# A change to a kernel

A Trainium2 kernel in raw Bass. Each change is traced through the code before it is run; then its result is given, and at the end why.

## The inputs

From the reference program:

~~~python
D_MODEL = 1024
BATCH = 1
SEQ = 1024
DEPTH = 2
DEC_BATCH = 8
DEC_SEQ = 8
PAST_LEN = 1024
PAGE_SIZE = 128
RWKV_HEADS = 12
RWKV_HS = 64
W_RWKV = RWKV_HEADS * RWKV_HS
LORA_W = 64
LORA_A = 64
LORA_V = 32
LNX_EPS = 64e-5
SHIFT_FIRST = 3 * W_RWKV + LORA_W + LORA_A
SHIFT_REST = SHIFT_FIRST + LORA_V
DIFF_HEADS = 6
DIFF_HD = 64
W_DIFF = DIFF_HEADS * 2 * DIFF_HD
MEM_TOKENS = 256
MEM_HEADS = 4
MEM_HD = 64
W_MEM = MEM_HEADS * MEM_HD
MIX = W_RWKV + W_MEM
ROPE_THETA = 10000.0
Q_BLOCK = 128
NORM_EPS = 1e-6
NEG_INF = -1e30
kernel_name = "yoco_rwkv7_diffattn_mem_decoder_step"
~~~

The reference program's inputs, by name, type and shape:

~~~text
x_prompt: float32 [1, 1024, 1024]
x_sample: float32 [8, 8, 1024]
mem_prompt: float32 [1, 256, 1024]
state_wkv: float32 [1, 8, 12, 64, 64]
state_shift: float32 [1, 8, 1024]
cache_k: float32 [80, 128, 6, 2, 64]
cache_v: float32 [80, 128, 6, 128]
cache_mem_k: float32 [2, 8, 256, 4, 64]
cache_mem_v: float32 [2, 8, 256, 4, 64]
page_table: int32 [8, 8]
norm_g: float32 [2, 1024]
a_w_in_first: float32 [1024, 3712]
a_mu_first: float32 [2432]
a_w_in_rest: float32 [0, 1024, 3744]
a_mu_rest: float32 [0, 2464]
a_w0: float32 [1, 768]
a_w_up: float32 [1, 64, 768]
a_a0: float32 [1, 768]
a_a_up: float32 [1, 64, 768]
a_v0: float32 [0, 768]
a_v_up: float32 [0, 32, 768]
a_k_k: float32 [1, 768]
a_k_a: float32 [1, 768]
a_r_k: float32 [1, 768]
a_lnx_g: float32 [1, 768]
a_lnx_b: float32 [1, 768]
kv_norm_g: float32 [1024]
kv_w: float32 [1024, 1536]
kv_k_g: float32 [64]
b_w_in: float32 [1, 1024, 2048]
b_q_g: float32 [1, 64]
b_lam: float32 [1, 4, 64]
b_subln_g: float32 [1, 128]
mem_norm_g: float32 [2, 1024]
mem_w_kv: float32 [2, 1024, 512]
mem_k_g: float32 [2, 64]
mem_q_g: float32 [2, 64]
w_out: float32 [2, 1024, 1024]
~~~

## The kernel

This version passes the check below. Parts that the changes do not touch are left out, as marked.

~~~python
import math
from contextlib import ExitStack
import numpy as np
import concourse.bass as bass
from concourse import mybir
F32 = mybir.dt.float32
I32 = mybir.dt.int32
ALU = mybir.AluOpType
ACT = mybir.ActivationFunctionType
X = mybir.AxisListType.X
P = 128
D = 1024
KC = D // P
SEQ = 1024
NT = SEQ // P
B = 8
TS = 8
NS = B * TS
# ... lines 19 to 22 left out
HS = 64
# ... lines 24 to 31 left out
NEG = -1e30
LAM_INIT = 0.8 - 0.6 * math.exp(-0.3)
LEAD = 220
# ... lines 35 to 40 stand in the diff
    out = []
    def put(name, a):
        nonlocal at
        a = np.asarray(a, np.float32).reshape(a.shape[0], -1)
        full = np.zeros((P, a.shape[1]), np.float32)
        full[:a.shape[0]] = a
        parts[name] = (at, a.shape[1])
        at += a.shape[1]
        out.append(full)
    s_, t_ = t[:, None], t[None, :]
    put("ident", np.eye(P))
    put("headsum", s_ // HS == t_ // HS)
    early = at
    h_, c64 = t[:, None] % HS, t[None, :HS]
    strict, incl = (h_ < c64), (h_ <= c64)
# ... lines 56 to 65 stand in the diff
    put("keep", np.broadcast_to(keep, (P, TT)))
    put("ownseq", h_ // TS == np.arange(B)[None, :])
    own_cols = (np.arange(B)[:, None] == (np.arange(NS) // TS)[None, :])
    put("owncols", np.broadcast_to(own_cols[None], (P, B, NS)))
# ... lines 70 to 77 left out
    half = 32
# ... lines 79 to 130 left out
    def sb(self, name, shape, dt=F32):
        return self.ctx.enter_context(self.nc.sbuf_tensor(f"{self.name}_{name}", shape, dt))
# ... lines 133 to 141 left out
def bcast(ap, shape):
    return ap.broadcast_to(shape)
# ... lines 144 to 161 left out
    at, w = _VEC[name]
    return vecs[:, at:at + w] if i is None else vecs[:, at + i:at + i + 1]
def row(rows, name, a=0, b=None):
    at, w = _ROW[name]
    return rows[:, at + a:at + (w if b is None else b)]
def const_view(const, name):
    part, at, w = _AT[name]
    return const[part][:, at:at + w]
# ... lines 170 to 175 left out
def front(nc, i, mem, base, vecs, eps, masks, rows, x_sb, xT, wide, bank, omu, lora, up, rw_w, mkT, mv, spare, spare2, out_k, out_v, shifts):
    FIRST = 5
    GROUPED = [range(0, FIRST), range(FIRST, NTILE)]
    with Stage(nc, "front") as st:
# ... lines 180 to 195 left out
        prev = spare[:, :, :].rearrange("p k t -> p (k t)")[:, 0:SEQ + 1]
# ... lines 197 to 200 left out
        (base_loaded, vecs_loaded, g_loaded, kgain_loaded, lw_loaded, late_loaded, cleared, mrstd_ready, mxh_ready,
         mem_turned, mxT_ready, mxg0_ready, mxg1_ready, kv_mm, ksq_ready, kss_ready, krstd_ready, kn_ready, v_ready, kn_turned,
         mkT_ready, rstd_ready, xn_ready, turned, act_out, dve_out, lora_mm, scaled, mixed, dve_chain, act_chain) = st.sems(
# ... lines 204 to 208 left out
        last = NS + B
        ident = const_view([base], "ident")
# ... lines 211 to 213 left out
        def _(sp):
# ... lines 215 to 224 left out
            sp.dma_start(x_sb[NS:last, NT, :], i["shift"]).then_inc(x_loaded[NT], 16)
# ... lines 226 to 251 left out
        def _(pe):
            def turns(tiles):
                for n in tiles:
                    pe.wait_ge(xn_ready, n + 1)
                    r = last if n == NT else P
                    for half in range(2):
# ... lines 258 to 263 left out
                        mm.then_inc(turned, 1)
# ... lines 265 to 302 left out
        def _(act):
# ... lines 304 to 314 left out
            def out(n):
                act.wait_ge(turned, 2 * n + 1)
# ... lines 317 to 379 left out
        def _(dve):
# ... lines 381 to 385 left out
            def out(n):
                dve.wait_ge(turned, 2 * n + 2)
# ... lines 388 to 390 left out
            def sums(layer):
                for n in range(2):
# ... lines 393 to 395 left out
                    nc.vector.tensor_reduce(kss[:, layer, n, :], ksq[:, n, :].rearrange("p (h d) -> p h d", h=4), X,
                                            ALU.add).then_inc(kss_ready, 1)
# ... lines 398 to 436 left out
            for j, (a, b) in enumerate(COLS):
# ... lines 438 to 442 left out
                if j == 2:
                    ins = nc.vector.scalar_tensor_tensor(out=lora[:, SEQ:TT].rearrange("p (b t) -> p b t", b=B),
                                                         in0=ps[:, SEQ - a:TT - a].rearrange("p (b t) -> p b t", b=B), scalar=omu_,
                                                         in1=prev_s[:, :, 0:TS], op0=ALU.mult, op1=ALU.add)
                ins.then_inc(mixed, 1)
CH = 64
# ... lines 449 to 455 stand in the diff
PARTS = [(i, k) for i, name in enumerate(PIECES) for k in range(KC if name[0] in "KRVG" else 1)]
SLOTS = 3 * NPC
# ... lines 458 to 475 left out
def rwkv_pairs(nc, w_in, state_d, new_state_p, new_state_s, const, vecs, rows, omu, xT, wide, bank, lora, up, w, mq, y_m, y_last, y_d):
    ident = const_view(const, "ident")
    headsum = const_view(const, "headsum")
# ... lines 479 to 484 stand in the diff
        beT, kaT = [st.sb(n, [P, TT]) for n in ("beT", "kaT")]
        sig = st.sb("sig", [P, TT])
        dinv = st.sb("dinv", [P, TT])
        dec = st.sb("dec", [P, NPC, CH + 1])
        dec_s = st.sb("dec_s", [P, B, TS + 1])
# ... lines 490 to 496 stand in the diff
        v_tok = st.sb("v_tok", [P, NCHUNK, HS])
        o_all = st.sb("o_all", [P, NCHUNK, HS])
        ov = st.sb("ov", [P, 2, NCHUNK, HS])
        xs = st.sb("xs", [P, 2, HS])
        xsc = st.sb("xsc", [P, HS])
        r_sb, sa_sb, rs_sb, sas_sb, out_p = [st.sb(n, [P, HS]) for n in ("r_sb", "sa_sb", "rs_sb", "sas_sb", "out_p")]
# ... lines 503 to 506 left out
        pc = st.sb("pc", [P, 2, NPC + B])
        stat = st.sb("stat", [P, 4, NCHUNK])
# ... lines 509 to 527 stand in the diff
        block = st.block()
        NG = GROUPS + 1
# ... lines 530 to 536 stand in the diff
            a, b = COL3[int(PIECES[i][1])]
            if PIECES[i][0] in "WAH":
                b = min(b, TT)
# ... lines 540 to 544 left out
        def chunks(t):
            return t[:, 0:SEQ].rearrange("p (n t) -> p n t", t=CH)
        def samples(t):
            return t[:, SEQ:TT].rearrange("p (b t) -> p b t", t=TS)
# ... lines 549 to 558 stand in the diff
            return k - (NG if STEPS[k][0] <= 2 else GROUPS)
        @block.sync
        def _(sp):
            for q in range(PAIRS):
                for i, job in enumerate(JOBS):
# ... lines 564 to 578 left out
        def _(pool):
            link = Chain(pool, pool_chain)
            def normalize(p):
# ... lines 582 to 590 left out
                nc.gpsimd.tensor_tensor(o_all[:, :, :], o_all[:, :, :], ov[:, p % 2], ALU.add).then_inc(on_ready, 1)
# ... lines 592 to 605 left out
        def _(pe):
            def turned(out, src, d):
                return pe.matmul(out, src, ident[d, d], start=True, stop=True)
# ... lines 609 to 618 left out
            def projection_part(q, x):
# ... lines 620 to 631 left out
                elif kind == "H":
                    pe.wait_ge(sq_ready, q + 1)
                    pe.matmul(out, headsum, kkT[:, a:b], start=True, stop=True).then_inc(piece_done, 1)
# ... lines 635 to 659 left out
            def fill(q, slot):
                if q < PAIRS:
                    for x in FILL[slot]:
                        projection_part(q, x)
                else:
                    for x in TFILL[slot]:
                        tail_part(x)
            def decay_products(p, f):
                b = (7 + f) % 8
                if 1 <= f < 8:
                    pe.wait_ge(tok_ready, 7 * p + f)
                if f == 7:
                    pe.wait_ge(ov_ready, p + 1)
                if f == 8:
                    pe.wait_ge(am_ready, NFILL * p + 1)
                for n in range(2 * f, min(2 * f + 2, NCHUNK)):
                    for i, src in enumerate((beT, kaT)):
                        for d in half:
                            at = n % 2 * 4 * CH + i * 2 * CH
# ... lines 679 to 690 stand in the diff
                else:
                    pe.wait_ge(y_gated, 3 * p + part)
                for n in range(8 * part, min(8 * part + 8, NCHUNK)):
                    for d in half:
                        mm = turned(bank[d, gated_bank(p, part), n % 8 * CH:(n % 8 + 1) * CH], o_all[d, n, :], d)
                mm.then_inc(y_turned, 1)
            def middle(p):
# ... lines 698 to 701 left out
                for c, src in enumerate((vT, beT, kaT)):
                    if c == 1:
                        pe.wait_ge(prep_ready, p + 1)
                    if c == 2:
                        pe.wait_ge(gate_read, 3 * (p + 1))
                    for part in range(2):
# ... lines 708 to 711 left out
                        mm.then_inc(tok_turned, 1)
# ... lines 713 to 715 left out
                for n in range(NCHUNK):
                    for hh, d in enumerate(half):
                        mm = pe.matmul(bank[d, 6, 3 * CH + n:3 * CH + n + 1], prT[d, n * CH:(n + 1) * CH], headsum[d, hh * HS:hh * HS + 1],
                                       start=True, stop=True)
                mm.then_inc(tok_turned, 1)
# ... lines 721 to 764 stand in the diff
                    for b in range(B):
                        for d in half:
                            mm = turned(bank[d, 2, b * HS:(b + 1) * HS], s0[d, b, :], d)
                    mm.then_inc(s0_turned, 1)
                if n == 3:
# ... lines 770 to 773 left out
                            pe.matmul(bank[d, 2, 0:HS], masked[d, 0, b, :], s1[d, b, :], start=(b == 0), stop=False)
                    for d in half:
                        mm = pe.matmul(bank[d, 2, 0:HS], am[d, NPC, 2, :], v_tok[d, NPC, :], start=False, stop=True)
# ... lines 777 to 784 stand in the diff
                    for b in range(B):
                        for d in half:
                            pe.matmul(bank[d, 2, 2 * HS:3 * HS], masked[d, 1, b, :], s1[d, b, :], start=(b == 0), stop=False)
                    for d in half:
                        pe.matmul(bank[d, 2, 2 * HS:3 * HS], am[d, NPC, 1, :], sas_sb[d, :], start=False, stop=False)
# ... lines 790 to 805 left out
            def recurrence(p):
                for n in range(NPC):
# ... lines 808 to 810 left out
                    if n >= 1:
                        pe.wait_ge(x_ready, NPC * p + n)
                        for d in half:
                            mm = pe.matmul(bank[d, 0, 0:HS], arT[d, p % 2, n, 0, :], x[d, :], start=False, stop=True)
                    mm.then_inc(r_mm, 1)
# ... lines 816 to 819 left out
                        pe.matmul(bank[d, 3, 0:HS], tok[d, 1, n, :], v_tok[d, n, :], start=True, stop=False)
                    for d in half:
                        pe.matmul(bank[d, 1, at:at + HS], am[d, n, 3, :], v_tok[d, n, :], start=True, stop=False)
# ... lines 823 to 833 stand in the diff
                        mm = pe.matmul(bank[d, 3, 0:HS], tok[d, 0, n, :], sa_sb[d, :], start=False, stop=True)
                    mm.then_inc(y_mm, 1)
                    for d in half:
                        mm = pe.matmul(bank[d, 1, at:at + HS], am[d, n, 1, :], sa_sb[d, :], start=False, stop=True)
# ... lines 838 to 841 left out
                pe.wait_ge(x_ready, NPC * (p + 1))
# ... lines 843 to 856 left out
        def _(act):
# ... lines 858 to 894 left out
            def feed(q, n):
# ... lines 896 to 911 left out
                if n == 4:
                    act.wait_ge(mix_read, 9 * q + 3)
                    nc.scalar.activation(kkT, kT[:, :], ACT.Square, scale=vec(vecs, "k_k", q)).then_inc(sq_ready, 1)
# ... lines 915 to 917 left out
                if n == 8:
                    act.wait_ge(cum_ready, q + 1)
                    nc.scalar.activation(dec[:, :, 1:CH + 1], chunks(cum), ACT.Exp, scale=-W_GATE)
                    nc.scalar.activation(dec_s[:, :, 1:TS + 1], samples(cum), ACT.Exp, scale=-W_GATE)
                    nc.scalar.activation(dinv[:, :], cum[:, :], ACT.Exp, scale=W_GATE).then_inc(dec_ready, 1)
                if n == 11:
                    act.wait_ge(h_read, 3 * (q + 1))
                    nc.scalar.activation(rnT[:, :], rnT[:, :], ACT.Ln).then_inc(rn_ln, 1)
                if n == 12:
                    act.wait_ge(rn_ln, q + 1)
                    nc.scalar.activation(rnT[:, :], rnT[:, :], ACT.Exp, scale=-0.5).then_inc(rn_ready, 1)
# ... lines 929 to 934 left out
            for p in range(PAIRS):
                for c in range(3):
                    for part in range(2):
                        act.wait_ge(tok_turned, 7 * p + 2 * c + part + 1)
                        dst = v_tok if c == 0 else tok[:, c - 1]
                        nc.scalar.copy(dst[:, 8 * part:8 * part + 8, :].rearrange("p n i -> p (n i)"), bank[:, 2 * c + part, :]).then_inc(tok_ready, 1)
                act.wait_ge(tok_turned, 7 * (p + 1))
# ... lines 942 to 954 stand in the diff
                    if n == 2:
                        act.wait_ge(s0_turned, p + 1)
                        nc.scalar.copy(s1[:, :, :].rearrange("p b i -> p (b i)"), bank[:, 2, :]).then_inc(s0_ready, 1)
                    if n == 4:
                        act.wait_ge(rs_mm, p + 1)
                        nc.scalar.copy(rs_sb[:, :], bank[:, 2, 0:HS]).then_inc(rs_ready, 1)
                    if n == 8:
                        act.wait_ge(o_mm, 2 * p + 1)
                        nc.scalar.copy(o_all[:, 0:8, :].rearrange("p n i -> p (n i)"), bank[:, 1, :]).then_inc(o_ready, 1)
                        act.wait_ge(os_mm, p + 1)
                        nc.scalar.copy(o_all[:, NPC, :], bank[:, 2, 2 * HS:3 * HS]).then_inc(o_ready, 1)
                    if n == 12:
# ... lines 967 to 969 left out
                        nc.scalar.copy(out_s[:, :, :].rearrange("p b i -> p (b i)"), bank[:, 2, :]).then_inc(st_ready, 1)
                    feed(p + 1, n)
                act.wait_ge(o_mm, 2 * (p + 1))
                nc.scalar.copy(o_all[:, 8:16, :].rearrange("p n i -> p (n i)"), bank[:, 1, :]).then_inc(o_ready, 1)
                act.wait_ge(x_turned, p + 1)
                nc.scalar.copy(out_p[:, :], bank[:, 0, 4 * HS:5 * HS]).then_inc(st_ready, 1)
# ... lines 976 to 978 left out
            for i in range(len(TAIL) - 3, len(TAIL)):
                tail_read(i)
# ... lines 981 to 986 stand in the diff
            nc.vector.tensor_scalar(hv[:, 2, :], vec(vecs, "k_a"), -0.5, 1.0, ALU.mult, ALU.add)
            nc.vector.tensor_scalar(hv[:, 3, :], vec(vecs, "k_a"), 0.5, None, ALU.mult)
# ... lines 989 to 1004 left out
            def tail_read(i):
# ... lines 1006 to 1010 left out
                elif kind == "E":
# ... lines 1012 to 1017 left out
                    nc.vector.scalar_tensor_tensor(out=y_m[:, c, a:b], in0=y_m[:, c, a:b], scalar=1.0, in1=ps,
                                                   op0=ALU.add, op1=ALU.mult).then_inc(tail_gate, 1)
            def feed(q, n):
# ... lines 1021 to 1026 left out
                for i in ended(n):
# ... lines 1028 to 1034 left out
                    elif kind == "G":
                        e = min(b, TT)
                        dve.wait_ge(g_tanh, 3 * q + int(PIECES[i][1]) + 1)
                        nc.vector.scalar_tensor_tensor(out=gT[q % 2][:, a:e], in0=gT[q % 2][:, a:e], scalar=1.0, in1=ps[:, 0:e - a],
                                                       op0=ALU.add, op1=ALU.mult).then_inc(gate_read, 1)
                if n == 7:
                    dve.wait_ge(sig_ready, q + 1)
                    nc.vector.tensor_tensor_scan(cum[:, :], const_view(const, "keep"), sig[:, :], 0.0, ALU.mult, ALU.add).then_inc(cum_ready, 1)
                if n == 9:
                    dve.wait_ge(dec_ready, q + 1)
# ... lines 1045 to 1053 left out
                if n == 13:
                    link(nc.vector.scalar_tensor_tensor(out=prT[:, :], in0=rT[:, :], scalar=vec(vecs, "r_k", q), in1=kaT[:, :],
                                                        op0=ALU.mult, op1=ALU.mult))
                    dve.wait_ge(rn_ready, q + 1)
# ... lines 1058 to 1066 left out
                if n == 15:
                    nc.vector.tensor_tensor(kaT[:, :], kaT[:, :], dinv[:, :], ALU.mult)
                    nc.vector.scalar_tensor_tensor(out=beT[:, :], in0=beT[:, :], scalar=0.5, in1=dinv[:, :], op0=ALU.mult,
                                                   op1=ALU.mult).then_inc(prep_ready, 1)
# ... lines 1071 to 1074 left out
            def variances(p):
                dve.wait_ge(oc_ready, p + 1)
                nc.vector.tensor_reduce(stat[:, 1, :], o_sq, X, ALU.add).then_inc(var_ready, 1)
            def gated(p, part):
                a, b = 512 * part, min(512 * part + 512, TT)
                g = gT[p % 2][:, a:b]
# ... lines 1081 to 1091 stand in the diff
                if p >= 1:
                    means(p - 1)
                for f in range(NFILL):
                    dve.wait_ge(am_mm, NFILL * p + f + 1)
# ... lines 1096 to 1100 left out
                    else:
                        ins = nc.vector.tensor_tensor(am[:, NPC, :, :].rearrange("p a t -> p (a t)"), bank[:, b, 0:4 * CH],
                                                      const_view(const, "mask4s"), ALU.mult)
                    ins.then_inc(am_ready, 1)
                    if f == 5:
# ... lines 1106 to 1114 stand in the diff
                    steps = [(k, g) for k, (lv, g) in enumerate(STEPS) if lv == lev]
# ... lines 1116 to 1131 stand in the diff
                        link(nc.vector.tensor_scalar(xsc[:, :], xs[:, n % 2, :], pc[:, p % 2, n:n + 1], None, ALU.mult))
                    dve.wait_ge(sa_mm, NPC * p + n + 1)
                    nc.vector.tensor_copy(sa_sb[:, :], bank[:, 0, HS:2 * HS]).then_inc(sa_ready, 1)
                    dve.wait_ge(y_mm, NPC * p + n + 1)
# ... lines 1136 to 1169 left out
class MemoryQueries:
    JOBS = [("q", 0), ("q", 1), ("g", 0), ("s", 0), ("s", 1), ("g", 1)]
# ... lines 1172 to 1174 left out
    def begin(self, st):
        self.sq = st.sb("mq_sq", [P, 2, TT])
        self.w_loaded = [st.sem(f"mq_w_loaded{n}") for n in range(4)]
        (self.gained, self.ready, self.q_read, self.s_read, self.g_read, self.tanh_ready, self.sq_ready, self.rn_ready,
         self.done) = st.sems("mq_gained mq_ready q_read s_read g_read tanh_ready mq_sq_ready rn_ready done")
    def psum(self, m):
        at = (LEAD, 1536 + LEAD)[m % 2]
# ... lines 1182 to 1186 left out
    def pool(self, pool):
        for n in range(4):
            pool.wait_ge(self.w_loaded[n], 16)
            self.nc.gpsimd.tensor_tensor(self.w[n], self.w[n], bcast(self.gain.unsqueeze(2), [P, KC, P]), ALU.mult).then_inc(self.gained, 1)
    def pe(self, pe, m):
        kind, c = self.JOBS[m]
        if m >= 2:
            before, cc = self.JOBS[m - 2]
            pe.wait_ge({"q": self.q_read, "s": self.s_read, "g": self.g_read}[before], cc + 1)
# ... lines 1196 to 1206 left out
    def act(self, act, m):
# ... lines 1208 to 1217 left out
        if c == 1:
            act.wait_ge(self.s_read, 2)
            for cc in range(2):
                nc.scalar.activation(sq[:, cc, :], sq[:, cc, :], ACT.Exp, scale=-0.5).then_inc(self.rn_ready, 1)
        nc.scalar.activation(self.gates[c], self.psum(m), ACT.Tanh, scale=0.5).then_inc(self.tanh_ready, 1)
    def dve(self, dve, m):
# ... lines 1224 to 1228 left out
        elif kind == "g":
            if c == 1:
                for cc in range(2):
                    dve.wait_ge(self.rn_ready, cc + 1)
# ... lines 1233 to 1236 left out
            nc.vector.scalar_tensor_tensor(out=g, in0=g, scalar=1.0, in1=self.psum(m), op0=ALU.add, op1=ALU.mult).then_inc(self.g_read, 1)
POINTS = 3 * NT + 4
class FirstSums:
    def __init__(self, nc, w_d, w, ys, y_d, y_r, h, h_load, bank):
        self.nc, self.w_d, self.w, self.ys, self.y_d, self.y_r, self.h, self.h_load, self.bank = nc, w_d, w, ys, y_d, y_r, h, h_load, bank
# ... lines 1242 to 1288 left out
    def dve(self, dve, point):
        for x in self.share[point]:
# ... lines 1291 to 1298 left out
            self.nc.vector.tensor_tensor(hh, hh, self.bank[0:r, 5 + 2 * (u % 2), :], ALU.add).then_inc(self.added, 1)
class PromptGates:
    def __init__(self, nc, w_d, chunks, w, gain, xT, gates, bank):
        self.nc, self.w_d, self.chunks, self.w, self.gain, self.xT, self.gates, self.bank = nc, w_d, chunks, w, gain, xT, gates, bank
        last = len(chunks) - 2
# ... lines 1304 to 1347 left out
    def dve(self, dve, point):
        for x in self.share[point]:
            u, k = self.parts[x]
            if k == KC - 1:
# ... lines 1352 to 1354 left out
                self.nc.vector.scalar_tensor_tensor(out=g, in0=g, scalar=1.0, in1=ps, op0=ALU.add, op1=ALU.mult).then_inc(self.read, 1)
def memory_attention(nc, name, layer, mqT, mkT, mv, cmk, cmv, gates, const, ones, bank, between, scratch=None, ahead=()):
    ident = const_view(const, "ident")
    SC = HS ** -0.5
    with Stage(nc, name) as st:
        both = st.sb("both", [P, 4096])
# ... lines 1361 to 1401 left out
        def _(pe):
# ... lines 1403 to 1443 left out
            for b in range(B):
# ... lines 1445 to 1450 left out
                mm.then_inc(turned, 1)
# ... lines 1452 to 1486 left out
        def _(act):
            def turned_out(n, part):
                act.wait_ge(w_turned, 2 * n + part + 1)
                nc.scalar.copy(pT[:, n % 2, 4 * part:4 * part + 4, :].rearrange("p i t -> p (i t)"), bank[:, 4, :]).then_inc(pT_ready, 1)
# ... lines 1491 to 1507 left out
            for b in range(B):
                act.wait_ge(turned, b + 1)
                nc.scalar.copy(kT[:, b, :, :].rearrange("p c t -> p (c t)"), bank[:, b % 2, :]).then_inc(kT_ready, 1)
# ... lines 1511 to 1513 left out
            nc.scalar.copy(bc[:, :], bank[:, 0, 0:256]).then_inc(bc_ready, 1)
# ... lines 1515 to 1519 left out
        def _(dve):
# ... lines 1521 to 1533 left out
            def gated(n):
                dve.wait_ge(o_mm, n + 1)
                y = gates[:, :, n * P:(n + 1) * P]
                nc.vector.scalar_tensor_tensor(out=y, in0=bank[:, 6, 0:2 * P].rearrange("p (c t) -> p c t", c=2),
                                               scalar=0.5, in1=y, op0=ALU.mult, op1=ALU.mult).then_inc(y_ready, 1)
# ... lines 1539 to 1568 left out
            nc.vector.tensor_reduce(red[:, :].rearrange("p (b c) -> p b c", b=B), ps_[:, :, :, :].rearrange("p b k c -> p b c k"), X,
                                    ALU.add).then_inc(sum_ready, 1)
# ... lines 1571 to 1581 left out
def last_sums_and_norm(nc, name, w, ys, h, xT, bank, ident, h_store, next_w, next_src, next_gain):
# ... lines 1583 to 1585 left out
    with Stage(nc, name) as st:
# ... lines 1587 to 1590 left out
        cleared, unit_mm, added, rstd_ready, xn_ready, turned, act_out, dve_out, next_loaded, act_chain, stored = st.sems(
# ... lines 1592 to 1608 left out
        def _(pe):
# ... lines 1610 to 1620 left out
            def turns(tiles):
                for n in tiles:
                    m, r = AT[n], rows_of(n)
                    pe.wait_ge(xn_ready, m + 1)
                    for half in range(2):
# ... lines 1626 to 1630 left out
                        mm.then_inc(turned, 1)
# ... lines 1632 to 1637 left out
        def _(act):
# ... lines 1639 to 1647 left out
            def out(tiles):
                for n in tiles:
                    m, r = AT[n], rows_of(n)
                    act.wait_ge(turned, 2 * m + 1)
                    nc.scalar.copy(xT[:, 0:4, n * P:n * P + r], ring(2 * m).rearrange("p (k t) -> p k t", k=4)[:, :, 0:r]).then_inc(act_out, 1)
# ... lines 1653 to 1659 left out
        def _(dve):
            def adds(tiles):
                for n in tiles:
                    r = rows_of(n)
                    for half in range(2):
# ... lines 1665 to 1667 left out
                        nc.vector.tensor_tensor(hh, hh, bank[0:r, j % 4, :], ALU.add).then_inc(added, 1)
# ... lines 1669 to 1704 left out
        two = st.sb("two", [P, 2])
# ... lines 1706 to 2022 left out
def prompt_outputs(nc, QT, subs, gates, ident, bank, ahead):
    with Stage(nc, "attno") as st:
        sq = st.sb("sq", [P, 2, NT, P])
        ss = st.sb("ss", [P, DH * NT])
        sq_ready, ss_ready, rs_ready, on_ready, turned, y_ready, ahead_loaded, dve_chain, act_chain = st.sems(
# ... lines 2028 to 2047 left out
        def _(dve):
            link = Chain(dve, dve_chain)
            def gated(j):
                h, half = divmod(j, 2)
                dve.wait_ge(turned, j + 1)
                y = gates[:, h, half * 512:(half + 1) * 512]
                nc.vector.scalar_tensor_tensor(out=y, in0=bank[:, j % 8, :], scalar=0.5, in1=y, op0=ALU.mult,
                                               op1=ALU.mult).then_inc(y_ready, 1)
# ... lines 2056 to 2080 left out
        self.nc, self.w, self.ys, self.h, self.h_last, self.h_load, self.h_store, self.early, self.bank = (
            nc, w, ys, h, h_last, h_load, h_store, early, bank)
# ... lines 2083 to 2095 left out
        for half in range(2):
# ... lines 2097 to 2112 left out
        for half in range(2):
# ... lines 2114 to 2147 left out
        for half in range(2):
# ... lines 2149 to 2151 left out
def sample_attention(nc, pages_d, cache_k, cache_v, KT, QT, V, lam, subs, gates, const, ident, bank, wide, scratch, spare, between):
# ... lines 2153 to 2161 left out
    with Stage(nc, "samp") as st:
        kp = flat[:, 0:KR * 768].rearrange("p (r c) -> p r c", r=KR)
        at = KR * 768
# ... lines 2165 to 2210 left out
        def _(pe):
# ... lines 2212 to 2223 left out
            def group(h):
                return slice(QG * (h % H3), QG * (h % H3 + 1))
# ... lines 2226 to 2302 left out
        def _(dve):
# ... lines 2304 to 2317 left out
            for b in range(B):
                before = slice((b - 1) * TS, b * TS)
# ... lines 2320 to 2363 left out
def build(nc, ins, outs):
    with ExitStack() as ctx:
        def sb(name, shape, dt=F32):
            return ctx.enter_context(nc.sbuf_tensor(name, shape, dt))
        psum = ctx.enter_context(nc.psum_tensor("psum", [P, 4096], F32))
        wide = psum[:, :]
        bank = psum[:, :].rearrange("p (b c) -> p b c", b=8)
# ... lines 2371 to 2376 left out
        ident = const_view([base], "ident")
        (y_p, y_s, st_p, sh_p, k_p, v_p, mk_p, mv_p, st_s, sh_s, k_s, v_s) = outs
        i = ins
        y_d = nc.dram_tensor("gated", (P, KC, TT), F32).ap()
# ... lines 2381 to 2386 left out
        with ExitStack() as c2:
# ... lines 2388 to 2390 left out
            masks = c2.enter_context(nc.sbuf_tensor("masks", [P, _CONST[1].shape[1]], F32))
            rows = c2.enter_context(nc.sbuf_tensor("rows", [P, NROW // 2], F32))
            const = [base, masks]
# ... lines 2394 to 2399 left out
        const = [base, None, late]
# ... lines 2401 to 2438 left out
        sums = PromptSums(nc, w_rows, y, h_rows, QT[:, DH - 1, 0:512], h_tiles, (y_p, y_s), 3, bank)
# ... lines 2440 to 2484 left out
~~~

## The check

Each version is built for the chip and then run in the instruction-level simulator with its race detector on. The run must end, and the outputs must be finite and agree with the reference within bounds. A version can fail by a data race, a semaphore race, a deadlock, NaN or inf, wrong values, a read of memory that it has not written, or a refusal by the build. The simulator fills memory that was never written with NaN and refuses most reads of bytes that still belong to an earlier tile.

## Change 1, to the kernel above

~~~diff
--- before.py
+++ after.py
@@ -35,6 +35,7 @@
 COLS = [(0, 512 - LEAD), (512 - LEAD, 1024 - LEAD), (1024 - LEAD, TX)]
 def rows_of(n):
     return P if n < NT else NS
+QB = 32
 def make_constants():
     t = np.arange(P)
     parts, at = {}, 0
@@ -56,10 +57,11 @@
     own = (h_ // TS == c64 // TS)
     put("mask4", np.stack([strict, incl] * 2, 1))
     put("mask4s", np.stack([strict & own, incl & own] * 2, 1))
-    put("pair1", (h_ // 2 == c64 // 2) & strict)
-    for b in (2, 4, 8, 16, 32):
-        put(f"pair{b}", (h_ // b % 2 == 1) & (c64 // b == h_ // b - 1))
-    put("id2", h_ == c64)
+    b_, c32 = t[:, None] % QB, t[None, :QB]
+    put("pair1", (b_ // 2 == c32 // 2) & (c32 < b_))
+    for b in (2, 4, 8, 16):
+        put(f"pair{b}", (b_ // b % 2 == 1) & (c32 // b == b_ // b - 1))
+    put("idq", b_ == c32)
     keep = np.ones(TT)
     keep[0:SEQ:HS] = 0
     keep[SEQ::TS] = 0
@@ -449,7 +451,7 @@
 NCHUNK = TT // CH
 NPC = NCHUNK - 1
 GROUPS = NPC // 4
-LEVELS = [2, 4, 8, 16, 32]
+LEVELS = [2, 4, 8, 16]
 STEPS = [(lev, g) for lev in range(len(LEVELS)) for g in range(GROUPS + 1) if g < GROUPS or LEVELS[lev] < TS]
 COL3 = [(0, 384), (384, 768), (768, TX)]
 PIECES = "K0 K1 K2 W0 R0 W1 R1 W2 H0 R2 A0 H1 V0 A1 H2 V1 A2 V2 G0 G1 G2".split()
@@ -479,6 +481,7 @@
     own_cols = const_view(const, "owncols").rearrange("p (b t) -> p b t", b=B)
     own_seq = const_view(const, "ownseq")
     half = [slice(0, HS), slice(HS, P)]
+    quarter = [slice(q * QB, (q + 1) * QB) for q in range(4)]
     with Stage(nc, "rwkv") as st:
         prev_s = st.sb("prev_s", [P, B, TS + 1])
         kT, rT, vT, aT = mq[:, 0, :], mq[:, 1, :], y_m[:, 0, :], y_m[:, 1, :]
@@ -490,7 +493,8 @@
         gT = [st.sb("gT", [P, TT]), y_last]
         arT = st.sb("arT", [P, 2, NCHUNK, 2, CH])
         am = st.sb("am", [P, NCHUNK, 4, CH])
-        ee = st.sb("ee", [P, NCHUNK, CH])
+        ee = st.sb("ee", [P, NPC, CH])
+        ee_s = st.sb("ee_s", [P, 1, QB])
         dd = st.sb("dd", [P, NCHUNK, CH])
         mm_ = st.sb("mm", [P, NCHUNK, CH])
         tok = st.sb("tok", [P, 2, NCHUNK, HS])
@@ -509,19 +513,22 @@
         hv = st.sb("hv", [P, 4, PAIRS])
         kkT = dd[:, :, :].rearrange("p n t -> p (n t)")
         prev = mm_[:, :, :].rearrange("p n t -> p (n t)")
+        ddq = kkT[:, 0:NCHUNK * QB].rearrange("p (n t) -> p n t", t=QB)
+        eeq = kkT[:, NCHUNK * QB:2 * NCHUNK * QB].rearrange("p (n t) -> p n t", t=QB)
+        mmq = prev[:, 0:NCHUNK * QB].rearrange("p (n t) -> p n t", t=QB)
         rnT, prT, cum, out_s = beT, sig, kaT, s0
         o_sq = dinv[:, :].rearrange("p (n i) -> p n i", i=HS)
         q_sq = (beT, kaT)
         w_loaded = [st.sem(f"w_loaded{i}") for i in range(2)]
         (s0_loaded, hv_ready, piece_done, prev_ready, mix_read, th_read, h_read, g_tanh, gate_read, sq_ready, sig_ready,
-         cum_ready, dec_ready, rn_ln, rn_ready, prep_ready, tok_turned, tok_ready, am_mm, am_ready, ov_ready, e0_ready,
-         d0_turned, d0_ready, m_mm, m_ready, dm_mm, d_ready, e_turned, e_ready, fin_ready, r_mm, r_ready, sa_mm, sa_ready,
+         cum_ready, dec_ready, rn_ln, rn_ready, prep_ready, tok_turned, tok_ready, am_mm, am_ready, ov_ready,
+         d0_mm, d0_ready, t0_mm, t0_ready, m_mm, m_ready, dm_mm, d_ready, e_turned, e_ready, x_mm, cross_ready, fin_mm, fin_act, fin_dve, r_mm, r_ready, sa_mm, sa_ready,
          y_mm, x_ready, o_mm, o_ready, s0_turned, s0_ready, masked_ready, rs_mm, rs_ready, sas_mm, sas_ready, os_mm,
          ys_mm, ys_ready, s_turned, x_turned, st_ready, stored, mean_ready, oc_ready, var_ready, scale_ready, on_ready,
          y_turned, y_gated, y_stored, tail_mm, tail_q, tail_sq, tail_ln, tail_rn, tail_tanh, tail_gate, dve_chain, act_chain, pool_chain) = st.sems(
             "s0_loaded hv_ready piece_done prev_ready mix_read th_read h_read g_tanh gate_read sq_ready sig_ready "
-            "cum_ready dec_ready rn_ln rn_ready prep_ready tok_turned tok_ready am_mm am_ready ov_ready e0_ready "
-            "d0_turned d0_ready m_mm m_ready dm_mm d_ready e_turned e_ready fin_ready r_mm r_ready sa_mm sa_ready "
+            "cum_ready dec_ready rn_ln rn_ready prep_ready tok_turned tok_ready am_mm am_ready ov_ready "
+            "d0_mm d0_ready t0_mm t0_ready m_mm m_ready dm_mm d_ready e_turned e_ready x_mm cross_ready fin_mm fin_act fin_dve r_mm r_ready sa_mm sa_ready "
             "y_mm x_ready o_mm o_ready s0_turned s0_ready masked_ready rs_mm rs_ready sas_mm sas_ready os_mm "
             "ys_mm ys_ready s_turned x_turned st_ready stored mean_ready oc_ready var_ready scale_ready on_ready "
             "y_turned y_gated y_stored tail_mm tail_q tail_sq tail_ln tail_rn tail_tanh tail_gate dve_chain act_chain pool_chain")
@@ -530,7 +537,6 @@
         NFILL = (NCHUNK + 1) // 2
         NLEV = len(STEPS)
         LAST = len(LEVELS) - 1
-        NTURN = NLEV - GROUPS
         JOBS = "KRVG"
         W_CHUNK = {"K": 6, "R": 0, "V": 12, "G": 21}
         def psum_piece(i):
@@ -549,10 +555,14 @@
         def group(g):
             return slice(4 * g, 4 * g + 4) if g < GROUPS else slice(NPC, NCHUNK)
         def level_bank(g):
-            return bank[:, g, 0:4 * CH].rearrange("p (u t) -> p u t", t=CH) if g < GROUPS else bank[:, 7, 0:CH].unsqueeze(1)
+            return bank[:, g, 0:4 * QB].rearrange("p (u t) -> p u t", t=QB) if g < GROUPS else bank[:, 7, 0:QB].unsqueeze(1)
         def turn_bank(j, g):
             n = 4 if g < GROUPS else 1
-            return bank[:, j, 0:n * CH].rearrange("p (u t) -> p u t", t=CH)
+            return bank[:, j, 0:n * QB].rearrange("p (u t) -> p u t", t=QB)
+        def final_bank(g):
+            return bank[:, g, 0:4 * CH].rearrange("p (u t) -> p u t", t=CH)
+        def own_block(q):
+            return slice(q % 2 * QB, q % 2 * QB + QB)
         def gated_bank(p, part):
             return 7 if p < PAIRS - 1 else (0, 2, 3)[part]
         def before(k):
@@ -679,12 +689,62 @@
                             mm = pe.matmul(bank[d, b, at:at + 2 * CH], src[d, n * CH:(n + 1) * CH],
                                            arT[d, p % 2, n, :, :].rearrange("p c t -> p (c t)"), start=True, stop=True)
                 mm.then_inc(am_mm, 1)
-            def first_inverse(p, g):
-                pe.wait_ge(e0_ready, NG * p + g + 1)
-                for u in range(4 if g < GROUPS else 1):
-                    for d in half:
-                        mm = turned(bank[d, g, u * CH:(u + 1) * CH], ee[d, 4 * g + u, :], d)
-                mm.then_inc(d0_turned, 1)
+            def first_blocks(p, g):
+                pe.wait_ge(am_ready, NFILL * p + min(2 * g + 2, NFILL))
+                for u, n in enumerate(range(NCHUNK)[group(g)]):
+                    for q, d in enumerate(quarter):
+                        mm = pe.matmul(level_bank(g)[d, u, :], am[d, n, 0, own_block(q)], ident[d, d], start=True, stop=True)
+                mm.then_inc(d0_mm, 1)
+            def first_turn(p, g):
+                pe.wait_ge(d0_ready, NG * p + g + 1)
+                for u, n in enumerate(range(NCHUNK)[group(g)]):
+                    for d in quarter:
+                        mm = turned(level_bank(g)[d, u, :], ddq[d, n, :], d)
+                mm.then_inc(t0_mm, 1)
+            def block_products(p, lev, k, g):
+                if lev == 0:
+                    pe.wait_ge(t0_ready, NG * p + g + 1)
+                else:
+                    pe.wait_ge(d_ready, NLEV * p + before(k) + 1)
+                for u, n in enumerate(range(NCHUNK)[group(g)]):
+                    for q, d in enumerate(quarter):
+                        mm = pe.matmul(level_bank(g)[d, u, :], am[d, n, 0, own_block(q)], ddq[d, n, :], start=True, stop=True)
+                mm.then_inc(m_mm, 1)
+            def block_updates(p, lev, k, g):
+                pe.wait_ge(m_ready, NLEV * p + k + 1)
+                if lev >= 1:
+                    pe.wait_ge(e_ready, NLEV * p + before(k) + 1)
+                for u, n in enumerate(range(NCHUNK)[group(g)]):
+                    for d in quarter:
+                        mm = pe.matmul(level_bank(g)[d, u, :], eeq[d, n, :], mmq[d, n, :], start=True, stop=True)
+                mm.then_inc(dm_mm, 1)
+            def block_turn(p, k, g):
+                pe.wait_ge(d_ready, NLEV * p + k + 1)
+                if k >= 3:
+                    pe.wait_ge(e_ready, NLEV * p + k - 2)
+                for u, n in enumerate(range(NCHUNK)[group(g)]):
+                    for d in quarter:
+                        mm = turned(turn_bank(4 + k % 3, g)[d, u, :], ddq[d, n, :], d)
+                mm.then_inc(e_turned, 1)
+            def cross_products(p, k, g):
+                pe.wait_ge(d_ready, NLEV * p + k + 1)
+                for u, n in enumerate(range(NCHUNK)[group(g)]):
+                    for h in range(2):
+                        mm = pe.matmul(level_bank(g)[quarter[2 * h + 1], u, :], am[quarter[2 * h], n, 0, QB:CH], ddq[quarter[2 * h], n, :],
+                                       start=True, stop=True)
+                mm.then_inc(x_mm, 1)
+            def place_blocks(p, k, g):
+                pe.wait_ge(e_ready, NLEV * p + k + 1)
+                pe.wait_ge(cross_ready, GROUPS * p + g + 1)
+                for u, n in enumerate(range(NCHUNK)[group(g)]):
+                    for q, d in enumerate(quarter):
+                        pe.matmul(final_bank(g)[d, u, own_block(q)], ident[d, d], eeq[d, n, :], start=True, stop=True)
+            def place_cross(p, g):
+                for u, n in enumerate(range(NCHUNK)[group(g)]):
+                    for h in range(2):
+                        lower = quarter[2 * h + 1]
+                        mm = pe.matmul(final_bank(g)[quarter[2 * h], u, QB:CH], mmq[lower, n, :], eeq[lower, n, :], start=True, stop=True)
+                mm.then_inc(fin_mm, 1)
             def gated_turn(p, part):
                 if part == 0:
                     pe.wait_ge(on_ready, p + 1)
@@ -721,44 +781,35 @@
                 for f in range(NFILL):
                     decay_products(p, f)
                     if f >= 3 and f % 2 == 1:
-                        first_inverse(p, f // 2 - 1)
-                first_inverse(p, GROUPS - 1)
-                first_inverse(p, GROUPS)
+                        first_blocks(p, f // 2 - 1)
+                    if f >= 6 and f % 2 == 0:
+                        first_turn(p, f // 2 - 3)
+                first_blocks(p, GROUPS - 1)
+                first_blocks(p, GROUPS)
+                first_turn(p, 2)
                 for lev in range(len(LEVELS)):
                     steps = [(k, g) for k, (lv, g) in enumerate(STEPS) if lv == lev]
                     for k, g in steps:
-                        if lev == 0:
-                            pe.wait_ge(d0_ready, NG * p + g + 1)
-                        else:
-                            pe.wait_ge(d_ready, NTURN * p + before(k) + 1)
-                        for u, n in enumerate(range(NCHUNK)[group(g)]):
-                            for d in half:
-                                mm = pe.matmul(level_bank(g)[d, u, :], am[d, n, 0, :], dd[d, n, :], start=True, stop=True)
-                        mm.then_inc(m_mm, 1)
+                        if lev == 0 and g == 3:
+                            first_turn(p, 3)
+                            first_turn(p, GROUPS)
+                        block_products(p, lev, k, g)
                     for k, g in steps:
-                        pe.wait_ge(m_ready, NLEV * p + k + 1)
-                        if lev >= 1:
-                            pe.wait_ge(e_ready, NTURN * p + before(k) + 1)
-                        for u, n in enumerate(range(NCHUNK)[group(g)]):
-                            for d in half:
-                                if lev < LAST:
-                                    mm = pe.matmul(level_bank(g)[d, u, :], ee[d, n, :], mm_[d, n, :], start=True, stop=True)
-                                else:
-                                    mm = pe.matmul(level_bank(g)[d, u, :], mm_[d, n, :], ee[d, n, :], start=True, stop=True)
-                        mm.then_inc(dm_mm, 1)
-                    if lev < LAST:
-                        for k, g in steps:
-                            pe.wait_ge(d_ready, NTURN * p + k + 1)
-                            if k >= 3:
-                                pe.wait_ge(e_ready, NTURN * p + k - 2)
-                            for u, n in enumerate(range(NCHUNK)[group(g)]):
-                                for d in half:
-                                    mm = turned(turn_bank(4 + k % 3, g)[d, u, :], dd[d, n, :], d)
-                            mm.then_inc(e_turned, 1)
+                        block_updates(p, lev, k, g)
+                    for k, g in steps:
+                        if lev == LAST:
+                            cross_products(p, k, g)
+                        block_turn(p, k, g)
                     if lev >= 2 and p >= 1:
                         gated_turn(p - 1, lev - 2)
-                pe.wait_ge(e_ready, NTURN * (p + 1))
-                pe.wait_ge(fin_ready, GROUPS * (p + 1))
+                last = NLEV - GROUPS
+                place_blocks(p, last, 0)
+                for g in range(1, GROUPS):
+                    place_blocks(p, last + g, g)
+                    place_cross(p, g - 1)
+                if p >= 1:
+                    gated_turn(p - 1, 2)
+                place_cross(p, GROUPS - 1)
             def sample_part(p, n):
                 if n == 1:
                     pe.wait_ge(s0_loaded, 16 * (p + 1))
@@ -777,8 +828,8 @@
                     mm.then_inc(rs_mm, 1)
                 if n == 5:
                     pe.wait_ge(rs_ready, p + 1)
-                    for d in half:
-                        mm = pe.matmul(bank[d, 2, HS:2 * HS], ee[d, NPC, :], rs_sb[d, :], start=True, stop=True)
+                    for d in quarter:
+                        mm = pe.matmul(bank[d, 2, HS:2 * HS], ee_s[d, 0, :], rs_sb[d, :], start=True, stop=True)
                     mm.then_inc(sas_mm, 1)
                 if n == 7:
                     pe.wait_ge(sas_ready, p + 1)
@@ -823,11 +874,16 @@
                     if n >= 1:
                         for d in half:
                             pe.matmul(bank[d, 1, at:at + HS], arT[d, p % 2, n, 1, :], x[d, :], start=False, stop=False)
+                    if n == 0:
+                        fill(p + 1, 0)
+                    if n % 4 == 0:
+                        pe.wait_ge((fin_act, fin_dve)[n // 4 % 2], 2 * p + n // 8 + 1)
                     pe.wait_ge(r_ready, NPC * p + n + 1)
                     for d in half:
                         mm = pe.matmul(bank[d, 0, HS:2 * HS], ee[d, n, :], r_sb[d, :], start=True, stop=True)
                     mm.then_inc(sa_mm, 1)
-                    fill(p + 1, 3 * n)
+                    if n > 0:
+                        fill(p + 1, 3 * n)
                     fill(p + 1, 3 * n + 1)
                     pe.wait_ge(sa_ready, NPC * p + n + 1)
                     for d in half:
@@ -942,13 +998,22 @@
                 nc.scalar.copy(v_tok[:, NPC, :], bank[:, 6, 0:CH])
                 nc.scalar.copy(tok[:, :, NPC, :], bank[:, 6, CH:3 * CH].rearrange("p (c i) -> p c i", c=2)).then_inc(tok_ready, 1)
                 for g in range(NG):
-                    act.wait_ge(d0_turned, NG * p + g + 1)
-                    nc.scalar.copy(dd[:, group(g), :], turn_bank(g, g)).then_inc(d0_ready, 1)
-                for k, (lev, g) in enumerate(STEPS[:NTURN]):
-                    act.wait_ge(e_turned, NTURN * p + k + 1)
-                    nc.scalar.copy(ee[:, group(g), :], turn_bank(4 + k % 3, g)).then_inc(e_ready, 1)
+                    act.wait_ge(t0_mm, NG * p + g + 1)
+                    nc.scalar.copy(eeq[:, group(g), :], level_bank(g)).then_inc(t0_ready, 1)
+                for k, (lev, g) in enumerate(STEPS):
+                    if lev == LAST:
+                        act.wait_ge(x_mm, GROUPS * p + g + 1)
+                        nc.scalar.copy(mmq[:, group(g), :], level_bank(g)).then_inc(cross_ready, 1)
+                    act.wait_ge(e_turned, NLEV * p + k + 1)
+                    out = ee_s[:, :, :] if g == GROUPS and lev == 1 else eeq[:, group(g), :]
+                    nc.scalar.copy(out, turn_bank(4 + k % 3, g)).then_inc(e_ready, 1)
                     if k == NG - 1 and p >= 1:
                         output_scale(p - 1)
+                for g in (0, 2):
+                    act.wait_ge(fin_mm, GROUPS * p + g + 1)
+                    for h in range(2):
+                        nc.scalar.copy(ee[quarter[2 * h], group(g), 0:QB], final_bank(g)[quarter[2 * h], :, 0:QB])
+                    nc.scalar.copy(ee[:, group(g), QB:CH], final_bank(g)[:, :, QB:CH]).then_inc(fin_act, 1)
                 for n in range(NPC):
                     act.wait_ge(r_mm, NPC * p + n + 1)
                     nc.scalar.copy(r_sb[:, :], bank[:, 0, 0:HS]).then_inc(r_ready, 1)
@@ -981,6 +1046,8 @@
         @block.vector
         def _(dve):
             link = Chain(dve, dve_chain)
+            for h in range(2):
+                nc.vector.memset(ee[quarter[2 * h + 1], :, 0:QB], 0.0)
             nc.vector.memset(dec[:, :, 0:1], 1.0)
             nc.vector.memset(dec_s[:, :, 0:1], 1.0)
             nc.vector.tensor_scalar(hv[:, 0, :], vec(vecs, "w0"), 0.5, None, ALU.mult)
@@ -1081,11 +1148,12 @@
                 dve.wait_ge(y_turned, 3 * p + part + 1)
                 nc.vector.scalar_tensor_tensor(out=g, in0=bank[:, gated_bank(p, part), 0:b - a], scalar=0.5, in1=g, op0=ALU.mult,
                                                op1=ALU.mult).then_inc(y_gated, 1)
-            def start_inverse(g):
-                e = ee[:, group(g), :]
+            def start_inverse(p, g):
                 n = 4 if g < GROUPS else 1
-                link(nc.vector.tensor_tensor(e, am[:, group(g), 0, :], bcast(const_view(const, "pair1").unsqueeze(1), [P, n, CH]), ALU.mult))
-                nc.vector.tensor_tensor(e, e, bcast(const_view(const, "id2").unsqueeze(1), [P, n, CH]), ALU.add).then_inc(e0_ready, 1)
+                d = ddq[:, group(g), :]
+                dve.wait_ge(d0_mm, NG * p + g + 1)
+                link(nc.vector.tensor_tensor(d, level_bank(g), bcast(const_view(const, "pair1").unsqueeze(1), [P, n, QB]), ALU.mult))
+                nc.vector.tensor_tensor(d, d, bcast(const_view(const, "idq").unsqueeze(1), [P, n, QB]), ALU.add).then_inc(d0_ready, 1)
             for n in range(NPC + 1):
                 feed(0, n)
             for p in range(PAIRS):
@@ -1106,9 +1174,10 @@
                         dve.wait_ge(tok_ready, 7 * (p + 1))
                         nc.vector.tensor_tensor(ov[:, p % 2], v_tok[:, :, :],
                                                 bcast(bank[:, 6, 3 * CH:3 * CH + NCHUNK].unsqueeze(2), [P, NCHUNK, HS]), ALU.mult).then_inc(ov_ready, 1)
-                    if f % 2 == 1 or f == 8:
-                        dve.wait_ge(am_ready, NFILL * p + f + 1)
-                        start_inverse(f // 2)
+                    if f >= 3 and f % 2 == 1:
+                        start_inverse(p, f // 2 - 1)
+                start_inverse(p, GROUPS - 1)
+                start_inverse(p, GROUPS)
                 if p >= 1:
                     variances(p - 1)
                 for lev, b in enumerate(LEVELS):
@@ -1116,16 +1185,20 @@
                     for k, g in steps:
                         n = 4 if g < GROUPS else 1
                         dve.wait_ge(m_mm, NLEV * p + k + 1)
-                        nc.vector.tensor_tensor(mm_[:, group(g), :], level_bank(g),
-                                                bcast(const_view(const, f"pair{b}").unsqueeze(1), [P, n, CH]), ALU.mult).then_inc(m_ready, 1)
+                        nc.vector.tensor_tensor(mmq[:, group(g), :], level_bank(g),
+                                                bcast(const_view(const, f"pair{b}").unsqueeze(1), [P, n, QB]), ALU.mult).then_inc(m_ready, 1)
                     for k, g in steps:
                         dve.wait_ge(dm_mm, NLEV * p + k + 1)
-                        if lev < LAST:
-                            nc.vector.tensor_tensor(dd[:, group(g), :], level_bank(g), dd[:, group(g), :], ALU.add).then_inc(d_ready, 1)
-                        else:
-                            nc.vector.tensor_tensor(ee[:, group(g), :], level_bank(g), ee[:, group(g), :], ALU.add).then_inc(fin_ready, 1)
+                        nc.vector.tensor_tensor(ddq[:, group(g), :], level_bank(g), ddq[:, group(g), :], ALU.add).then_inc(d_ready, 1)
                     if lev >= 2 and p >= 1:
                         gated(p - 1, lev - 2)
+                for g in (1, 3):
+                    dve.wait_ge(fin_mm, GROUPS * p + g + 1)
+                    for h in range(2):
+                        nc.vector.tensor_copy(ee[quarter[2 * h], group(g), 0:QB], final_bank(g)[quarter[2 * h], :, 0:QB])
+                    nc.vector.tensor_copy(ee[:, group(g), QB:CH], final_bank(g)[:, :, QB:CH]).then_inc(fin_dve, 1)
+                if p >= 1:
+                    gated(p - 1, 2)
                 for n in range(NPC):
                     if n >= 1:
                         dve.wait_ge(x_ready, NPC * p + n)
~~~

### Trace

1. Hunks in order.
   - Constants: adds `QB = 32`. `pair1`..`pair16` and `idq` become 32 columns wide; `pair32` and `id2` go.
   - `LEVELS` loses 32.
   - `quarter` gives four 32-partition slices.
   - `ee` shrinks to NPC chunks and `ee_s` is new. `ddq` and `eeq` alias `dd`; `mmq` aliases `mm_`.
   - Semaphores: `e0_ready`, `d0_turned`, `fin_ready` leave. `d0_mm`, `t0_mm`, `t0_ready`, `x_mm`, `cross_ready`, `fin_mm`, `fin_act`, `fin_dve` arrive. `NTURN` leaves.
   - `level_bank` and `turn_bank` are narrowed; `final_bank(g)` is bank g, columns 0:256.
   - PE: new inverse helpers and a new `middle`, with its last two waits removed.
   - `sample_part` reads `ee_s`. `recurrence` gets `fill(p + 1, 0)` moved and a fin wait at `n % 4 == 0`.
   - ACT and DVE: new evacuations, a memset of `ee`, and a moved `gated(p - 1, 2)`.

2. Counts. TT = 1088, so NCHUNK = 17, NPC = 16, GROUPS = 4, NG = 5, NFILL = 9. `STEPS` has 5 + 5 + 4 + 4 = 18 entries. `before(k)` subtracts 5 for levels up to 2: k = 5 gives 0, k = 10 gives 5. It subtracts 4 at level 3: k = 14 gives 10, which is level 2, group 0. These match. `ddq` takes columns 0:544, `eeq` 544:1088, `mmq` 0:544; all lie inside 1088 columns and are disjoint.

3. Is the algebra right? `first_blocks` multiplies `am[d, n, 0, own_block(q)]` transposed by the identity, so the lower-triangular block A lands in the bank. `pair1` now keeps `c32 < b_` and `idq` adds I, giving D. `block_products` gives A·D. `block_updates` gives `eeq`ᵀ·`mmq` = D·M. Levels 2, 4, 8, 16 finish a 32-block. `cross_products` forms A21·D1 in quarter 2h+1. `place_cross` forms (A21·D1)ᵀ·D2ᵀ in quarter 2h, columns 32:64, which is the missing upper block of Dᵀ. The remaining corner is `nc.vector.memset(ee[quarter[2 * h + 1], :, 0:QB], 0.0)`, run once and never overwritten. Values agree with a 64-wide inverse.

4. Samples: 8-blocks need levels 2 and 4 only. k = 9 (lev 1, g 4) sends the turn to `ee_s`, shape [P, 1, 32] on both sides. PE reads it at n == 5 in `sample_part`, after `place_blocks` waited `e_ready` >= 18p + 15. It is written before its read and ordered.

5. Does the start deadlock or overwrite? `decay_products` uses bank (7+f)%8. At f = 3, `first_blocks(p, 0)` writes bank 0 after `am_ready` >= 9p + 2, by when f = 1's bank 0 is evacuated. g = 1 waits 4 (bank 1 is f = 2); g = 2 waits 6 (bank 2 is f = 3); g = 3 waits 8 (bank 3 is f = 4); g = 4 waits 9 (bank 7 is f = 8). DVE at f = 3 waits `d0_mm` 5p + 1, which PE issues after its f = 3 products. PE at f = 6 wants `d0_ready` 5p + 1, given by DVE at f = 3. At lev 0, `first_turn` 3 and 4 precede product 3. No cycle appears.

6. Level loop. `block_turn` uses bank 4 + k%3 and for k >= 3 waits `e_ready` >= 18p + k - 2, the copy of k-3. For k = 0..2, banks 4 to 6 were freed by `am_ready` = 9p + 9. At the last level ACT takes `x_mm` then `e_turned`, and PE emits them in that order. `cross_products` fills only quarters 1 and 3. ACT copies all of bank g; quarters 0 and 2 hold finite update results that nobody reads. `place_blocks` overwrites bank g only after `cross_ready` >= 4p + g + 1, so ACT's read is covered there.

7. Two row tiles in one bank and quadrant: `place_blocks(g)` writes quadrant 2h from row tile 2h, and `place_cross(g)` writes it from row tile 2h+1. The Trainium skill's PSUM page says such writes collide if simultaneous. No semaphore separates them. Other groups' matmuls stand between: 16 for g = 0..2, and for g = 3 the 8 of `place_cross(2)`, plus `gated_turn` when p >= 1. That makes overlap less likely but is not itself a wait, so this stays a lesser doubt.

8. Who protects `final_bank` while it is read? The removed line was `pe.wait_ge(fin_ready, GROUPS * (p + 1))`, at the end of `middle`. It held PE until DVE had read all four banks 0..3. The new `middle` ends at `place_cross(p, GROUPS - 1)`, whose increment takes `fin_mm` to 4p + 4, and PE waits on nothing after it. The readers are ACT for g = 0 and 2, and DVE for g = 1 and 3. DVE reads bank 3 only after `fin_mm` >= 4p + 4, so after the very last matmul of `middle`.

9. `recurrence`, p = 0, n = 0, in PE order. The first product (lines left out) goes to bank 0 and increments `r_mm`. Next comes `pe.matmul(bank[d, 3, 0:HS], tok[d, 1, n, :], v_tok[d, n, :], start=True, stop=False)`. Next comes `pe.matmul(bank[d, 1, at:at + HS], am[d, n, 3, :], ...)`. Then `fill(p + 1, 0)`, and only then `pe.wait_ge((fin_act, fin_dve)[n // 4 % 2], 2 * p + n // 8 + 1)`, which at n = 0 is `fin_act` >= 1. The waits on `fin_dve` come at n = 4 (>= 1) and n = 12 (>= 2).

10. Does another edge order DVE's read of bank 3 before that write? DVE executes `nc.vector.tensor_copy(ee[:, group(g), QB:CH], final_bank(g)[:, :, QB:CH])` for g = 3 over bank 3, columns 32:64 in u = 0, and columns 0:32 in quarters 0 and 2. PE writes bank 3, columns 0:64, on both halves: the same bytes. The printed waits between (`r_ready`, `sa_ready`) come after the write. PE's last DVE-side knowledge is `d_ready` at level 3, plus for p >= 1 a `y_gated` from before the copies. Lines 808-810 and 816-819 are left out, but the diff does not alter them, so they cannot name `fin_dve`, and `fin_ready` no longer exists.

11. The same holds elsewhere. ACT's read of bank 0 (g = 0) has no edge before the n = 0 write signalled by `r_mm`, since `fin_act` is waited later. DVE's read of bank 1 (g = 1) has none before the n = 0 output matmul. The new waits protect the reads of `ee`, but not the PSUM banks being reused. For bank 3 the timing is tight too: the copy starts when `place_cross(3)` completes, just as PE streams on into banks 0, 3 and 1. The skill's PSUM page calls a TensorE write beside another engine's access of one bank and quadrant a collision.

12. Remaining places. `gated(p - 1, 2)` has its PE turn after `y_gated` from part 1, so no cycle. `kkT` is rewritten by ACT only at n == 4, after `r_mm` shows `place_cross` finished. Who writes `prev` next lies in lines left out.

13. Weighing: algebra, counts and legality hold. The row-tile overlap of step 7 is only possible. The missing order between the fin copies and the first recurrence matmuls is present on every schedule, from pair 0, and should be reported before any value is compared. The forecast is a data race on PSUM, bank 3 most plainly, with banks 0 and 1 alongside.

Verdict before the run: it fails with a data race (chance of passing: 6 in 100).

### Result

The version failed with a data race.

~~~text
PsumBankConflict: PSUM bank conflict (core 0): PE WRITE(psum) and the earlier PE WRITE(psum) both use PSUM bank 0, partitions 0-31, and nothing orders them: the earlier instruction is PE instruction #1434 and engine PE is only synchronized with PE instructions through #1373. PSUM collision: two Tensor Engine matmuls from different row tiles (stationary operands at SBUF partitions 0 and 32, tiling mode 32x32) write the same PSUM bank quadrant (partitions 0-31 and 0-31) without ordering. The PE array runs different row tiles of one tiling mode concurrently; on trn2 this is NRT error 1004 (PSUM_COLLISION) at 4 or more fp32 columns per matmul and silently wrong sums at 1-2 columns.
Prior Instruction I-2116 :  PE Matmult out=[dt.float32@psum_set+192:[[4096, 32], [1, 32]]] in=[dt.float32@rwkv_dd_set+640:[[1088, 32], [1, 32]], dt.float32@base_set:[[256, 32], [1, 32]]] start_tensor_calc=True stop_tensor_calc=True tile_size=(32, 32) tile_position=(0, 0) 
Current Instruction I-2138 :  PE Matmult out=[dt.float32@psum_set+32:[[4096, 32], [1, 32]]] in=[dt.float32@rwkv_dd_set+35360:[[1088, 32], [1, 32]], dt.float32@rwkv_mm_set+34816:[[1088, 32], [1, 32]]] start_tensor_calc=True stop_tensor_calc=True tile_size=(32, 32) tile_position=(32, 0) 
~~~

## Trying a fix

Step 7 named it: I-2116 is `place_blocks(0)` at u=3, column 192, row tile 0; I-2138 is `place_cross(0)` at u=0, column 32, row tile 32. A completion wait must separate them. Steps 8 to 11 name unguarded reuse of the final banks, mended too by waits ending `middle`.

~~~diff
--- before.py
+++ after.py
@@ -523,5 +523,5 @@
         (s0_loaded, hv_ready, piece_done, prev_ready, mix_read, th_read, h_read, g_tanh, gate_read, sq_ready, sig_ready,
          cum_ready, dec_ready, rn_ln, rn_ready, prep_ready, tok_turned, tok_ready, am_mm, am_ready, ov_ready,
-         d0_mm, d0_ready, t0_mm, t0_ready, m_mm, m_ready, dm_mm, d_ready, e_turned, e_ready, x_mm, cross_ready, fin_mm, fin_act, fin_dve, r_mm, r_ready, sa_mm, sa_ready,
+         d0_mm, d0_ready, t0_mm, t0_ready, m_mm, m_ready, dm_mm, d_ready, e_turned, e_ready, x_mm, cross_ready, blocks_placed, fin_mm, fin_act, fin_dve, r_mm, r_ready, sa_mm, sa_ready,
          y_mm, x_ready, o_mm, o_ready, s0_turned, s0_ready, masked_ready, rs_mm, rs_ready, sas_mm, sas_ready, os_mm,
          ys_mm, ys_ready, s_turned, x_turned, st_ready, stored, mean_ready, oc_ready, var_ready, scale_ready, on_ready,
@@ -529,5 +529,5 @@
             "s0_loaded hv_ready piece_done prev_ready mix_read th_read h_read g_tanh gate_read sq_ready sig_ready "
             "cum_ready dec_ready rn_ln rn_ready prep_ready tok_turned tok_ready am_mm am_ready ov_ready "
-            "d0_mm d0_ready t0_mm t0_ready m_mm m_ready dm_mm d_ready e_turned e_ready x_mm cross_ready fin_mm fin_act fin_dve r_mm r_ready sa_mm sa_ready "
+            "d0_mm d0_ready t0_mm t0_ready m_mm m_ready dm_mm d_ready e_turned e_ready x_mm cross_ready blocks_placed fin_mm fin_act fin_dve r_mm r_ready sa_mm sa_ready "
             "y_mm x_ready o_mm o_ready s0_turned s0_ready masked_ready rs_mm rs_ready sas_mm sas_ready os_mm "
             "ys_mm ys_ready s_turned x_turned st_ready stored mean_ready oc_ready var_ready scale_ready on_ready "
@@ -739,6 +739,8 @@
                 for u, n in enumerate(range(NCHUNK)[group(g)]):
                     for q, d in enumerate(quarter):
-                        pe.matmul(final_bank(g)[d, u, own_block(q)], ident[d, d], eeq[d, n, :], start=True, stop=True)
+                        mm = pe.matmul(final_bank(g)[d, u, own_block(q)], ident[d, d], eeq[d, n, :], start=True, stop=True)
+                mm.then_inc(blocks_placed, 1)
             def place_cross(p, g):
+                pe.wait_ge(blocks_placed, GROUPS * p + g + 1)
                 for u, n in enumerate(range(NCHUNK)[group(g)]):
                     for h in range(2):
@@ -811,4 +813,6 @@
                     gated_turn(p - 1, 2)
                 place_cross(p, GROUPS - 1)
+                pe.wait_ge(fin_act, 2 * (p + 1))
+                pe.wait_ge(fin_dve, 2 * (p + 1))
             def sample_part(p, n):
                 if n == 1:
~~~

Each group's placing matmuls increment once, so count 4p + g + 1 orders them before that group's cross matmuls. The final waits order all four evacuations before the recurrence, and both engines reach them without needing a later PE instruction. One more semaphore is spent. Left-out fill lines, now run before the first `r_ready` wait, and aliases of `dd` and `mm` may hide another race; otherwise a pass is likely. Chance of passing: 77 in 100.

The patched version passed the check.

The pass confirms the row-tile repair; the patched version was not run on a chip. `blocks_placed` cures that fault with a real completion order. The two waits at the end of `middle` supply the order of steps 8 to 11, but no run tested them alone. They give up the overlap of the first recurrence matmuls with the final copies, ask for bank 2's copy earlier than the printed n = 0 writes need, and make the `n % 4 == 0` waits redundant.

## Why change 1 failed

The rule is in the message and in the Trainium skill's PSUM page: different row tiles of one tiling mode must not write one bank and quadrant at once, and software must order them. The older kernel's 64-wide inverse used the same `half` slice `d` for operands and output, so each output quadrant had one row tile. The two reported writes have 19 matmuls between them; whether they overlap on a chip was not tested.

The trace in hindsight. The verdict was right, but its leading cause was not the reported one. Step 7 had the real pair and ranked it low; steps 8 to 11 chose another.
Step 7, "16 for g = 0..2": 16 holds for g = 0 only; for g = 1 and 2 it is 24, 8 of `place_cross(g - 1)` plus 16.
Step 13, "only possible": the order is missing on every schedule.
Step 6, "copies all of bank g": `level_bank(g)` is 4·32 = 128 of 512 columns.
Steps 9 to 11 rest partly on left-out lines. The missing order they describe, of the final copies before the n = 0 writes, is likely real. The patched version adds it together with the repair of step 7's fault, so the pass does not show it was needed. The result settles only step 7's doubt.

To carry over. When matmuls are split into 32-partition tiles and one reads a different row quarter than the quadrant it writes, find every other row tile writing that bank and quadrant and require a semaphore from its completion; intervening matmuls are not an order.
